# A change to a kernel

A Trainium2 kernel in Tile. Each change is traced through the code before it is run; then its result is given, and at the end why.

## The inputs

From the reference program:

~~~python
D_MODEL = 1024
BATCH = 1
SEQ = 256
DEPTH = 1
N_HEADS_A = 8
HEAD_DIM = 64
WIDTH_A = N_HEADS_A * HEAD_DIM
IDX_HEADS = 8
IDX_DIM = 64
TOPK_MAX = 256
N_HEADS_B = 8
WIDTH_B = N_HEADS_B * HEAD_DIM
N_BUCKETS = 32
MAX_DISTANCE = 128
PEER_HEADS = 8
N_KEYS = 128
N_EXPERTS = N_KEYS * N_KEYS
PEER_QDIM = 256
PEER_HALF = PEER_QDIM // 2
PEER_TOPK = 16
Q_BLOCK = 128
TOK_CHUNK = 128
EPS = 1e-6
IN_SPLIT_SIZES = (WIDTH_A, WIDTH_A, WIDTH_A,
                  IDX_HEADS * IDX_DIM, IDX_DIM, IDX_HEADS,
                  WIDTH_B, WIDTH_B, WIDTH_B,
                  D_MODEL, D_MODEL)
IN_WIDTH = 3 * WIDTH_A + IDX_HEADS * IDX_DIM + IDX_DIM + IDX_HEADS + 3 * WIDTH_B + 2 * D_MODEL
MEM_LEN = 256
CONV_CH = D_MODEL // 4
MOBA_WIDTH = D_MODEL // 2
N_MOBA_HEADS = MOBA_WIDTH // HEAD_DIM
GLA_WIDTH = D_MODEL // 4
N_GLA_HEADS = 4
GLA_DV = GLA_WIDTH // N_GLA_HEADS
GLA_DK = GLA_DV // 2
GLA_KEY_WIDTH = N_GLA_HEADS * GLA_DK
GLA_GATE_RANK = 16
GLA_CHUNK = 64
def setup_inputs(seed=0):
    out = dict(first_inputs(seed))
    for name, value in second_inputs(seed + 1).items():
        if name != "x":
            out[name + "_2"] = value
    return out
def setup_inputs(seed=0):
    import zlib
    import numpy as np
    out = dict(_drawn_inputs(seed))
    spreads = {}
    factors = {'b_ada': 3.869,
     'norm1_g': 3.13,
     'norm2_g': 2.907,
     'sc_conv_b_2': 6.102,
     'gla_b_gate_2': 8.0,
     'gla_norm_g_2': 4.015,
     'norm_xattn_g_2': 8.0,
     'norm_mem_g_2': 7.302,
     'ffn_conv_b_2': 23.552,
     'norm_ffn_g_2': 8.0}
    for name, (base, spread) in spreads.items():
        noise = np.random.default_rng([zlib.crc32(name.encode()), seed]).standard_normal(out[name].shape)
        drawn = base * np.exp(spread * noise) if base else spread * noise
        out[name] = __import__('jax').numpy.asarray(drawn.astype(out[name].dtype))
    for name, factor in factors.items():
        out[name] = (out[name] * factor).astype(out[name].dtype)
    return out
~~~

## The kernel

This version passes the check below. Parts that the changes do not touch are left out, as marked.

~~~python
import math
from contextlib import ExitStack
import numpy as np
import concourse.bass as bass
import concourse.tile as tile
from concourse import mybir
FT = mybir.dt.float32
FR = mybir.dt.float32r
BF = mybir.dt.bfloat16
U32 = mybir.dt.uint32
AF = mybir.ActivationFunctionType
OP = mybir.AluOpType
AX = mybir.AxisListType
PSUM = bass.MemoryType.PSUM
DRAM = bass.MemoryType.DRAM
T = 256
D = 1024
KT = 8
EPS = 1e-6
NEG = -3.0e38
TAKEN = -3.4e38
ORDER = "awawawawwawawawa"
STICKS = "01ggg0gg1g20gg1g3g2g3gg2gg3"
SPLIT = 4
FIRST = 2
N_PRE = (33, 37, 40)
ROUTE_PER = (1, 1, 2)
class Scratch:
    def __init__(self, flat):
        self.flat, self.at, self.names = flat, 0, {}
    def tile(self, shape, dtype, name=None, tag=None, bufs=1):
        key = (name, tuple(shape))
        views = self.names.setdefault(key, [])
        if len(views) < bufs:
            n = int(np.prod(shape[1:]))
            v = self.flat[:shape[0], self.at:self.at + n]
            self.at += n
            assert self.at <= self.flat.shape[1]
            if len(shape) == 3:
                v = v.rearrange("p (a b) -> p a b", b=shape[2])
            elif len(shape) == 4:
                v = v.rearrange("p (a b c) -> p a b c", b=shape[2], c=shape[3])
            views.append(v if dtype == FT else v.bitcast(dtype))
        else:
            views.append(views.pop(0))
        return views[-1]
class Turns:
    def __init__(self, scratch, turns):
        self.scratch, self.turns = scratch, turns
    def tile(self, shape, dtype, name=None, tag=None, bufs=None):
        return self.scratch.tile(shape, dtype, name="w_" + name, bufs=bufs or self.turns)
class Net:
    def __init__(self, ctx, tc, ap, dbg=None):
        self.ctx = ctx
        self.tc, self.nc, self.ap, self.dbg = tc, tc.nc, ap, dbg or (lambda *a: None)
        self.const = ctx.enter_context(tc.tile_pool(name="const", bufs=1))
        self.raw = ctx.enter_context(tc.tile_pool(name="raw", bufs=4))
        self.split_p = ctx.enter_context(tc.tile_pool(name="split", bufs=3))
        self.psp = ctx.enter_context(tc.tile_pool(name="ps", bufs=2, space=PSUM))
        self.hnp = ctx.enter_context(tc.tile_pool(name="hnp", bufs=1, side="right"))
        self.dram = ctx.enter_context(tc.tile_pool(name="dram", bufs=1, space=DRAM))
    def ps(self, shape, tag="mm"):
        return self.psp.tile(shape, FT, name="ps_" + tag, tag=tag, bufs={"acc": 4, "mm": 2, "sm": 2}[tag])
    def weights(self, src, eng="v", hl=None, behind=None):
        nc = self.nc
        raw = self.raw.tile([128, 1024], FT, name="wraw")
        nc.sync.dma_start(raw, src)
        h, l = hl or [self.split_p.tile([128, 1024], FR, name=n) for n in ("wh", "wl")]
        nc.scalar.activation(h, raw, AF.Copy)
        with self.tc.issue_after(behind.ins) if behind else ExitStack():
            (nc.vector if eng == "v" else nc.gpsimd).tensor_tensor(l, raw, h.bitcast(FT), op=OP.subtract)
        return h, l
    def hi_lo(self, name):
        return [self.hnp.tile([128, KT, T], FR, name=f"{name}{i}", tag=f"hn{i}") for i in range(2)]
    def split(self, h, l, src, chunk=512):
        nc = self.nc
        n = 1
        for s in src.shape[1:]:
            n *= s
        if len(src.shape) == 3:
            step = max(1, chunk // src.shape[2])
            for i in range(0, src.shape[1], step):
# ... lines 83 to 88 left out
    def split_scaled(self, h, l, src, g):
        nc = self.nc
        nc.scalar.activation(h, src, AF.Copy, scale=g)
        self.last_low = nc.vector.scalar_tensor_tensor(l, src, g, h.bitcast(FT), op0=OP.mult, op1=OP.subtract)
    def mm3(self, out, a, b, first, last, **kw):
        mm = self.nc.tensor.matmul
        mm(out, a[0], b[0], start=first, stop=False, **kw)
        mm(out, a[0], b[1], start=False, stop=False, **kw)
        self.last_mm = mm(out, a[1], b[0], start=False, stop=last, **kw)
    def fm_block(self, w, x, kts=KT, off=0, out=None):
        ps = self.ps([128, T]) if out is None else out
        for k in range(kts):
            o = off + k * 128
            self.mm3(ps, (w[0][:, o:o + 128], w[1][:, o:o + 128]), (x[0][:, k, :], x[1][:, k, :]),
                     k == 0, k == kts - 1)
        return ps
    def tm_block(self, src, x, ncol, engs, consume):
        per = 1024 // ncol
        ps = [self.ps([128, ncol], "acc") for _ in range(2)]
        for c in range(KT // per):
            w = self.weights(src[c], engs[c % 2])
            for i in range(per):
                k = c * per + i
                for tb in range(2):
                    t = slice(tb * 128, tb * 128 + 128)
                    self.mm3(ps[tb], (x[0][:, k, t], x[1][:, k, t]),
                             (w[0][:, i * ncol:(i + 1) * ncol], w[1][:, i * ncol:(i + 1) * ncol]),
                             k == 0, k == KT - 1)
        for tb in range(2):
            consume(tb, ps[tb])
    def exp_ln_table(self, after):
        with self.tc.issue_after(after.ins):
            i = self.nc.scalar.add_instruction(mybir.InstLoadActFuncSet(
                act_func_set_id=6, name=self.nc.get_next_instruction_name(), engine=mybir.EngineType.Activation))
        return i.ins
    def rsqrt(self, pool, out, ms, shape):
        nc = self.nc
        r = pool.tile(shape, FT, name="rs_r")
        with self.tc.issue_after(self.table):
            nc.scalar.activation(r, ms, AF.Ln)
            self.last_exp = nc.scalar.activation(r, r, AF.Exp, scale=-0.5)
        t = pool.tile(shape, FT, name="rs_t")
        nc.vector.tensor_mul(t, r, r)
        nc.vector.tensor_mul(t, t, ms)
        nc.vector.tensor_scalar(t, t, -0.5, 1.5, op0=OP.mult, op1=OP.add)
        nc.vector.tensor_mul(out, r, t)
    def squares(self, pool, tot, x, j, eng=None):
        nc = self.nc
        sq = pool.tile([128, T], FT, name="sq", bufs=4 if eng else 2) if j else tot
        nc.scalar.activation(sq, x[:, j], AF.Square)
        if j:
            (eng or nc.vector).tensor_tensor(tot, tot, sq, op=OP.add)
    def square_sum(self, tot):
        ps = self.ps([128, 2], "sm")
        for tb in range(2):
            self.last_sum = self.nc.tensor.matmul(ps[:, tb:tb + 1], tot[:, tb * 128:tb * 128 + 128],
                                                  self.ones[:, :1], start=True, stop=True)
        return ps
    def rstd(self, pool, ps):
        ms = pool.tile([128, 2], FT, name="ms")
        self.nc.vector.tensor_scalar(ms, ps, 1.0 / D, EPS, op0=OP.mult, op1=OP.add)
        r = pool.tile([128, 2], FT, name="rcol")
        self.rsqrt(pool, r, ms, [128, 2])
        return r
    def spread(self, pool, rc, name):
        nc = self.nc
        r = pool.tile([128, T], FT, name=name)
        dg = pool.tile([128, 2, 128], FT, name="diag")
        ps = self.ps([128, 2, 128], "sm")
        for tb in range(2):
            nc.vector.tensor_scalar(dg[:, tb], self.ident, rc[:, tb:tb + 1], None, op0=OP.mult)
            self.last_sum = nc.tensor.matmul(ps[:, tb], self.ones, dg[:, tb], start=True, stop=True)
        nc.scalar.activation(r, ps.rearrange("p a b -> p (a b)"), AF.Copy)
        return r
    def all_squares(self, pool, x, name):
        tot = pool.tile([128, T], FT, name=name)
        for j in range(KT):
            self.squares(pool, tot, x, j)
        return tot
    def constants(self):
        nc, c = self.nc, self.const
        self.relx = c.tile([128, 256], FT, name="relx")
        nc.gpsimd.iota(self.relx, pattern=[[1, 256]], base=-128, channel_multiplier=-1,
                       allow_small_or_imprecise_dtypes=True)
        diag = self.relx[:, 128:256]
        self.ident = c.tile([128, 128], FT, name="ident")
        nc.vector.tensor_scalar(self.ident, diag, 0.0, None, op0=OP.is_equal)
        self.ones = c.tile([128, 128], FT, name="ones")
        nc.vector.memset(self.ones, 1.0)
        self.io128 = c.tile([128, 128], FT, name="io128")
        nc.gpsimd.iota(self.io128, pattern=[[1, 128]], base=0, channel_multiplier=0,
                       allow_small_or_imprecise_dtypes=True)
        self.vecs = c.tile([128, 7, 8], FT, name="vecs")
        self.b_ada = c.tile([128, 48], FT, name="b_ada")
        self.mod = c.tile([128, 48], FT, name="mod")
        self.gs = c.tile([128, 2, 8], FT, name="gs")
    def load_cond(self, pool):
        nc = self.nc
        row = pool.tile([1, D], FT, name="crow")
        nc.sync.dma_start(row, self.ap["c"])
        self.cond = pool.tile([128, D], FT, name="cond")
        for z in range(2):
            cs = slice(512 * z, 512 * z + 512)
            ps = self.ps([128, 512], "mm")
            nc.tensor.matmul(ps, self.ones[0:1, :], row[:, cs], start=True, stop=True)
            self.last_act = nc.scalar.activation(self.cond[:, cs], ps, AF.Silu)
        self.condd = self.dram.tile([1, D], FT, name="condd")
        nc.scalar.dma_start(self.condd, self.cond[0:1, :])
    def ada_one(self, pool, j, w=None):
        nc = self.nc
        if w is None:
            w = self.raw.tile([128, D], FT, name="wraw")
        nc.sync.dma_start(w, self.ap["w_ada"][j])
        junk = pool.tile([128, D], FT, name="junk")
        self.last_ada = nc.vector.scalar_tensor_tensor(junk, w, 1.0, self.cond, op0=OP.mult, op1=OP.mult,
                                                       accum_out=self.mod[:, j:j + 1])
    def ada_end(self, j0, j1):
        self.nc.vector.tensor_add(self.mod[:, j0:j1], self.mod[:, j0:j1], self.b_ada[:, j0:j1])
    def adaln(self, pool, y, r):
        nc = self.nc
        hl = self.hi_lo("hn2")
        for k in range(KT):
            z = pool.tile([128, T], FT, name="hn", tag="yt", bufs=2)
            nc.vector.tensor_mul(z, y[:, k], r)
            shift = self.mod[:, 24 + k:25 + k]
            nc.scalar.activation(hl[0][:, k], z, AF.Identity, bias=shift)
            nc.vector.scalar_tensor_tensor(hl[1][:, k], z, shift, hl[0][:, k].bitcast(FT), op0=OP.add, op1=OP.subtract)
        return hl
    def first_mixer(self):
        nc, tc, ap = self.nc, self.tc, self.ap
        with ExitStack() as es:
            x1 = es.enter_context(tc.tile_pool(name="x1", bufs=1, side="right"))
            x = self.x = x1.tile([128, KT, T], FT, name="x")
            P = es.enter_context(tc.tile_pool(name="m1", bufs=1))
            A = es.enter_context(tc.tile_pool(name="m1a", bufs=1))
            self.cm = P.tile([128, 256], FT, name="cm")
            nc.vector.tensor_scalar(self.cm, self.relx, 0.0, NEG, op0=OP.is_gt, op1=OP.mult)
            self.lower = P.tile([128, 128], FT, name="lower")
            nc.vector.tensor_scalar(self.lower, self.relx[:, 128:], 0.0, None, op0=OP.is_lt)
            self.upper = P.tile([128, 128], FT, name="upper")
            nc.vector.tensor_scalar(self.upper, self.relx[:, 128:], 0.0, None, op0=OP.is_gt)
            self.load_cond(A)
            sq = P.tile([128, KT, T], FT, name="sqs", tag="bias1")
            for k in range(0, KT, 2):
                nc.sync.dma_start(x[:, k:k + 2], ap["x"][:, k:k + 2])
                nc.scalar.activation(sq[:, k:k + 2], x[:, k:k + 2], AF.Square)
# ... lines 235 to 242 left out
            r = P.tile([128, T], FT, name="rstd")
            n1 = Scratch(P.tile([128, 3 * T], FT, name="norm1", tag="kx"))
            ms = n1.tile([128, T], FT, name="ms")
            with tc.issue_after(pair.ins):
                self.ada_one(A, 8)
            with tc.issue_after(self.last_ada.ins):
                mean = nc.vector.tensor_scalar(ms, ps, 1.0 / D, EPS, op0=OP.mult, op1=OP.add)
            with tc.issue_after(mean.ins):
                self.ada_one(A, 0)
            with tc.issue_after(self.last_ada.ins):
                self.rsqrt(n1, r, ms, [128, T])
            bg = P.tile([128, KT], FT, name="bg")
            nc.vector.scalar_tensor_tensor(bg, self.b_ada[:, 8:16], 1.0, self.vecs[:, 0], op0=OP.add, op1=OP.mult)
            xr = P.tile([128, KT, T], FT, name="xr", tag="sga")
            for k in range(0, KT, 2):
                nc.gpsimd.tensor_tensor(xr[:, k:k + 2], x[:, k:k + 2], r[:, None, :].to_broadcast([128, 2, T]),
                                        op=OP.mult)
            hn = self.hi_lo("hn0")
            qi = P.tile([128, 4, T], FT, name="qi", tag="qx")
            ki = P.tile([128, T], FT, name="ki")
            wiT = P.tile([128, T], FT, name="wiT")
            ka = P.tile([128, 4, T], FT, name="ka", tag="kx")
            spare = [P.tile([128, 2, D], FR, name=f"w0{i}", tag=t) for i, t in enumerate(("pT0", "hm1"))]
            spare = [[t[:, i] for t in spare] for i in range(2)]
            spare += [[P.tile([128, D], FR, name="w0" + t, tag=t) for t in ts]
                      for ts in (("pT1", "bias0"), ("ya0", "ya1"), ("yb0", "yb1"), ("va", "vb"))]
            first = []
            def first_block():
                i = len(first)
                w = self.weights(ap["w_in"][i], "g", spare.pop() if spare else None)
                first.append((w, self.ps([128, T], "acc" if i < 4 else "mm" if i < 6 else "sm")))
                for k in range(known):
                    first_product(i, k)
            def first_product(i, k):
                w, ps = first[i]
                o = slice(k * 128, k * 128 + 128)
                self.mm3(ps, (w[0][:, o], w[1][:, o]), (hn[0][:, k], hn[1][:, k]), k == 0, k == KT - 1)
            known = 0
            low = None
            for e in ORDER:
                if e == "w":
                    first_block()
                    continue
                k = known
                if k:
                    self.ada_one(A, 8 + k)
                    if low:
                        low()
                    self.ada_one(A, k)
# ... lines 292 to 294 left out
                y = P.tile([128, T], FT, name="y1", bufs=2)
                for t in (hn[0][:, k], y):
                    nc.scalar.activation(t, xr[:, k], AF.Identity, scale=self.gs[:, 0, k:k + 1],
                                         bias=self.mod[:, k:k + 1])
                nc.vector.tensor_tensor(hn[1][:, k], y, hn[0][:, k].bitcast(FT), op=OP.subtract)
                for i in range(len(first)):
                    first_product(i, k)
                known += 1
            for i, (w, ps) in enumerate(first):
# ... lines 304 to 311 left out
            W = es.enter_context(tc.tile_pool(name="m1w", bufs=2))
            wsrc = ap["w_in"]
            nb = [8]
            todo = list(range(16, 40))
            def behind():
                if todo:
                    self.ada_one(A, todo.pop(0))
            def blk():
                w = self.weights(wsrc[nb[0]], "g")
                nb[0] += 1
                if nb[0] > 17:
                    behind()
                return self.fm_block(w, hn)
            def fm(name, n, scale=1.0):
                t = P.tile([128, n, T], FT, name=name, tag=name[0] + "x")
                for j in range(n):
                    self.last_copy = nc.scalar.activation(t[:, j], blk(), AF.Copy, scale=scale)
                return t
            def tm(name):
                t = P.tile([128, 2, 512], FT, name=name)
                self.tm_block(wsrc[nb[0]:nb[0] + 4], hn, 512, "gg",
                              lambda tb, ps: nc.scalar.activation(t[:, tb], ps, AF.Copy))
                nb[0] += 4
                return t
            wi = P.tile([128, 2, 8], FT, name="wi")
# ... lines 337 to 340 left out
            with tc.issue_after(qi_last.ins):
                bk = P.tile([32, 384], FT, name="bk")
                nc.scalar.dma_start(bk, ap["bucket"])
                rb = P.tile([32, 8], FT, name="rb")
# ... lines 345 to 347 left out
                rr = P.tile([8, 384], FT, name="rr")
                nc.vector.tensor_copy(rr, ps[:8])
                line = self.dram.tile([8, 384], FT, name="line")[:, :]
                nc.scalar.dma_start(line, rr)
                rows = self.dram.tile([128, 8 * 384], FT, name="rows")[:, :]
                nc.scalar.dma_start(rows, bass.AP(tensor=line.tensor, offset=line.offset, ap=[[0, 128], [1, 8 * 384]]))
                bias = []
                for tb in range(2):
                    n = 128 * (tb + 1)
                    b = P.tile([128, 8, n], FT, name=f"bias{tb}")
                    nc.scalar.dma_start(b, bass.AP(tensor=rows.tensor, offset=rows.offset + 255 - 128 * tb,
                                                   ap=[[8 * 384 - 1, 128], [384, 8], [1, n]]))
                    bias.append(b)
            sel = []
            for tb in range(2):
                n = 128 * (tb + 1)
                cm = self.cm[:, 256 - n:]
                acc = P.tile([128, n], FT, name=f"acc{tb}")
                def add(h0, ps):
                    rel = W.tile([128, 512], FT, name="rel")
                    nh = ps.shape[1]
                    rv = rel[:, :nh * n].rearrange("p (a b) -> p a b", b=n)
                    nc.scalar.activation(rv, ps, AF.Relu)
                    for i in range(nh):
                        h = h0 + 2 * i
                        nc.vector.scalar_tensor_tensor(acc, rv[:, i], wi[:, tb, h:h + 1], cm if h == 0 else acc,
                                                       op0=OP.mult, op1=OP.add)
                self.scores(qi, ki, tb, n, slice(0, 4), add)
                m8 = W.tile([128, 8], FT, name="m8")
# ... lines 377 to 380 left out
                nc.vector.tensor_add(acc, acc, cm)
                sel.append(acc)
            self.dbg("sel1", sel[1])
            nc.scalar.activation(ka[:, 3], blk(), AF.Copy)
            qa = fm("qa", 4)
            va = tm("va")
            def dsa(tb, lg, hs, ps):
                d = lg[:, hs]
                nc.vector.scalar_tensor_tensor(d, ps, 0.125, d, op0=OP.mult, op1=OP.add)
                nc.vector.tensor_add(d, d, sel[tb][:, None, :].to_broadcast(list(ps.shape)))
                return d
            steps = self.probs(P, qa, ka, 8, True, bias, dsa)
# ... lines 393 to 395 left out
            ya = [P.tile([128, 4, T], FR, name=f"ya{i}") for i in range(2)]
# ... lines 397 to 399 left out
            yb = [P.tile([128, 4, T], FR, name=f"yb{i}") for i in range(2)]
            sg = [P.tile([128, 8, T], FT, name=nm) for nm in ("sga", "sgb")]
# ... lines 402 to 420 left out
            for j2 in range(4):
                wa = self.weights(ap["w_proj"][2 * j2], "g")
                wb = self.weights(ap["w_proj"][2 * j2 + 1])
                for i in range(2):
                    j = 2 * j2 + i
                    pa = self.fm_block(wa, ya, 4, i * 512)
                    m = W.tile([128, T], FT, name="m")
                    nc.vector.tensor_mul(m, pa, sg[0][:, j])
                    pb = self.fm_block(wb, yb, 4, i * 512)
                    m2 = W.tile([128, T], FT, name="m2")
# ... lines 431 to 433 left out
            tot = P.tile([128, T], FT, name="tot")
            gs = self.gs[:, 1]
            nc.vector.scalar_tensor_tensor(gs, self.mod[:, 32:40], 1.0, self.vecs[:, 1], op0=OP.add, op1=OP.mult)
            y2 = P.tile([128, KT, T], FT, name="y2", tag="sga")
            for j in range(8):
                ps = self.fm_block(self.weights(ap["w_out"][j]), mg)
                nc.vector.scalar_tensor_tensor(x[:, j], ps, self.mod[:, 16 + j:17 + j], x[:, j],
                                               op0=OP.mult, op1=OP.add)
# ... lines 442 to 444 left out
            self.xd = self.dram.tile([128, KT, T], FT, name="xd")
# ... lines 446 to 449 left out
    def scores(self, q, k, tb, n, pairs, consume):
        per = min(512 // n, pairs.stop - pairs.start)
        for g in range(pairs.start, pairs.stop, per):
            pss = [self.ps([128, per, n], "acc") for _ in range(2)]
            for i in range(per):
                for p in range(2):
                    s = slice(64 * p, 64 * p + 64)
                    kk = k[s, g + i, :n] if len(k.shape) == 3 else k[s, :n]
                    self.nc.tensor.matmul(pss[p][:, i], q[s, g + i, tb * 128:tb * 128 + 128], kk, start=True, stop=True)
            for p in range(2):
                consume(2 * g + p, pss[p])
    def probs(self, P, q, k, H, causal, lgs, logits, scale=None, ready=None):
        nc = self.nc
        dst = (P.tile([128, H, T], FT, name="pT0"), P.tile([128, H, 128 if causal else T], FT, name="pT1"))
        todo = []
        sts = [P.tile([128, 3, H], FT, name=f"st{tb}") for tb in range(2)]
        def group(tb, h0, ps):
# ... lines 467 to 482 left out
            if ready is None:
                todo.append((tb, hs))
            elif h0 % 2:
                todo.append((tb, slice(h0 - 1, h0 + 1)))
        for g in [slice(0, H // 2)] if ready is None else [slice(i, i + 1) for i in range(H // 2)]:
            if ready is not None:
# ... lines 489 to 492 left out
        for z, (tb, hs) in enumerate(todo):
            lg = lgs[tb]
            sbs = lg.shape[2] // 128
            hl = range(H)[hs]
            t = self.ps([128, sbs, len(hl), 128], "sm" if ready is None or z % 2 == 0 else "mm")
            for sb in range(sbs):
                for i, h in enumerate(hl):
# ... lines 500 to 507 left out
    def attend(self, W, y, pT, v, H, scale=None):
# ... lines 509 to 511 left out
        for hp in range(H // 2):
            ps = self.ps([128, T], "sm")
            for p in range(2):
                h = 2 * hp + p
                s = slice(64 * p, 64 * p + 64)
                nc.tensor.matmul(ps[s], v[:, 0, 64 * h:64 * h + 64], p0[:, h], start=True, stop=False,
                                 skip_group_check=True)
                nc.tensor.matmul(ps[s, off:], v[:, 1, 64 * h:64 * h + 64], p1[:, h], start=False, stop=True,
                                 skip_group_check=True)
            self.split(y[0][:, hp], y[1][:, hp], ps)
    def stick(self, W, hp, qb, kb, vb, yb):
        nc = self.nc
        zs = []
        for p in range(2):
# ... lines 526 to 528 left out
            self.last_mm = nc.tensor.matmul(z[:, 256:], kb[s, hp, 128:], qb[s, hp, 128:], start=True, stop=True)
            zs.append(z)
        yield
        az = W.tile([128, 2, 384], FT, name="az")
        lb = W.tile([128, 2, 384], FT, name="lb")
        l1 = W.tile([128, 2, 384], FT, name="l1")
# ... lines 535 to 541 left out
        def diag(t):
            return t.rearrange("q p (a b) -> q p a b", b=128)[:, :, 0::2, :]
        up = self.upper[:, None, None, :].to_broadcast([128, 2, 2, 128])
        nc.vector.tensor_mul(diag(l1), diag(l1), up)
        yield
        pss = []
        for p in range(2):
            ps = self.ps([128, 384], "sm")
            nc.tensor.matmul(ps, self.lower, l1[:, p], start=True, stop=False, skip_group_check=True)
            self.last_mm = nc.tensor.matmul(ps[:, 128:256], self.ones, l1[:, p, 256:], start=False, stop=True,
                                            skip_group_check=True)
            pss.append(ps)
        yield
        for p in range(2):
# ... lines 556 to 559 left out
        ps = self.ps([128, T], "sm")
        for p in range(2):
            s = slice(64 * p, 64 * p + 64)
            h = 2 * hp + p
            nc.tensor.matmul(ps[s], vb[:, 0, 64 * h:64 * h + 64], lb[:, p, :256], start=True, stop=False,
                             skip_group_check=True)
            self.last_mm = nc.tensor.matmul(ps[s, 128:], vb[:, 1, 64 * h:64 * h + 64], lb[:, p, 256:], start=False,
                                            stop=True, skip_group_check=True)
        yield
        self.split(yb[0][:, hp], yb[1][:, hp], ps)
    def peer(self):
        nc, tc, ap = self.nc, self.tc, self.ap
        hn = self.hn2
        P = self.ctx.enter_context(tc.tile_pool(name="p1", bufs=1))
        with ExitStack() as es:
            W = es.enter_context(tc.tile_pool(name="p1w", bufs=2))
            big = P.tile([128, 128, T], FT, name="big")
            flat = big.rearrange("p a b -> p (a b)")
            tail = Scratch(flat[:, 16384:])
            def carve(name, *shape, dtype=FT):
                return tail.tile([128, *shape], dtype, name=name)
            q = carve("q", 16, T)
            sk = carve("sk", 16, 128)
            nc.scalar.dma_start(sk, ap["sub_keys"])
            ws = [self.weights(ap["peer_wq"][j], "g") for j in range(FIRST)]
            pss = [self.ps([128, T], "acc") for _ in range(FIRST)]
            for k in range(KT):
                o = slice(k * 128, k * 128 + 128)
                for ps, w in zip(pss, ws):
                    self.mm3(ps, (w[0][:, o], w[1][:, o]), (hn[0][:, k], hn[1][:, k]), k == 0, k == KT - 1)
            for j in range(16):
                ps = pss[j] if j < FIRST else self.fm_block(self.weights(ap["peer_wq"][j]), hn)
                nc.scalar.activation(q[:, j], ps, AF.Copy)
            io = self.io128
            iB = [P.tile([128, T], BF, name=f"iB{c}") for c in range(2)]
            gB = [P.tile([128, T], BF, name=f"gB{z}") for z in range(3)]
            io4 = P.tile([128, 128, 4], BF, name="io4")
            nc.gpsimd.tensor_copy(io4, io[:, :, None].to_broadcast([128, 128, 4]))
            s_all = [carve(f"s{tb}", 16, 128) for tb in range(2)]
            cand = carve("cand", 8, 16, 16)
# ... lines 600 to 608 left out
            def topk(tb):
# ... lines 610 to 624 left out
                v4 = v16.rearrange("p (h c) k -> p h c k", c=2)
                nc.vector.tensor_tensor(cand, v4[:, :, 0, :, None].to_broadcast([128, 8, 16, 16]),
                                        v4[:, :, 1, None, :].to_broadcast([128, 8, 16, 16]), op=OP.add)
                cf = cand.rearrange("p h a b -> p h (a b)")
                for h in range(8):
# ... lines 630 to 640 left out
                for c in range(2):
                    nc.vector.tensor_tensor(eq, io[:, None, :16].to_broadcast([128, 128, 16]),
                                            pf[:, c, :, None].to_broadcast([128, 128, 16]), op=OP.is_equal)
                    nc.vector.tensor_tensor(prod.rearrange("p (h k) j -> p h k j", h=8),
                                            eq.rearrange("p (h k) j -> p h k j", h=8),
                                            i16f[:, :, c, None, :].to_broadcast([128, 8, 16, 16]), op=OP.mult)
                    nc.vector.tensor_reduce(ie[:, c], prod, axis=AX.X, op=OP.add)
                g = ie[:, 2].rearrange("p (h k) -> p h k", h=8)
                nc.vector.tensor_tensor(g, top, top[:, :, 0:1].to_broadcast([128, 8, 16]), op=OP.subtract)
            def exps():
                with tc.issue_after(self.last_act.ins):
                    for ie in ies:
                        nc.scalar.activation(ie[:, 2], ie[:, 2], AF.Exp)
            def gates(tb):
                ie = ies[tb]
                g = ie[:, 2].rearrange("p (h k) -> p h k", h=8)
                st = P.tile([128, 8], FT, name="gst")
# ... lines 658 to 672 left out
            def u_block(e, t, eng):
                ps = self.fm_block(self.weights(ap["peer_u"][e], eng), hn, out=self.ps([128, T], ("mm", "acc", "acc")[e % 3]))
                if t:
                    g = W.tile([128, T], FT, name="gelu", bufs=1)
                    self.last_act = nc.scalar.activation(g[:, :t], ps[:, :t], AF.Gelu)
                    nc.vector.tensor_mul(big[:, e, :t], big[:, e, :t], g[:, :t])
                if t < T:
                    self.last_act = nc.scalar.activation(big[:, e, t:], ps[:, t:], AF.Gelu)
            def route(t, n):
                shape = [128, 2, 128, 4]
                def spread(x, t):
                    x = x[:, t:t + 8].rearrange("p (g t) -> p g t", t=4)
                    return x[:, :, None, :].to_broadcast(shape)
                def onehot(name, a, x, op):
                    o = W.tile(shape, BF, name=name)
                    nc.vector.tensor_tensor(o, a, spread(x, t), op=op)
                    return o
# ... lines 690 to 721 left out
            def v_coef(e):
                c = W.tile([128, 2, T], FR, name="c", tag=("oa", "ob0", "ob1")[e % 3])
                self.split(c[:, 0], c[:, 1], big[:, e])
                return c
            def v_part(e, j, c, w):
                self.mm3(acc[j // 2][:, j % 2], (w[0][:, 128 * j:128 * j + 128], w[1][:, 128 * j:128 * j + 128]),
                         (c[:, 0], c[:, 1]), e == 0 and j % 2 == 0, e == 127, skip_group_check=True)
            for e in range(126):
                if e == 64:
                    self.cond = late.tile([128, D], FT, name="cond")
# ... lines 732 to 734 left out
                    x = self.x = late.tile([128, KT, T], FT, name="x")
# ... lines 736 to 738 left out
                if e == 96:
                    self.ada_end(40, 48)
                    g23 = late.tile([128, 2, 8], FT, name="g23")
                    nc.vector.tensor_mul(g23[:, 0], self.vecs[:, 2], self.vecs[:, 3])
                    nc.vector.tensor_mul(g23[:, 1], g23[:, 0], self.mod[:, 40:48])
                    xg = self.xg = late.tile([128, KT, T], FT, name="xg")
# ... lines 745 to 763 left out
    def xg_split(self, pool, x, g, name, tag=None):
        nc = self.nc
        hl = [pool.tile([128, KT, T], FR, name=f"{name}{i}", tag=tag[i] if tag else f"{name}{i}") for i in range(2)]
        for k in range(0, KT, 2):
            y = pool.tile([128, 2, T], FT, name="xgt", tag="yt", bufs=2)
            for i in range(2):
                nc.vector.tensor_scalar(y[:, i], x[:, k + i], self.vecs[:, g, k + i:k + i + 1], None, op0=OP.mult)
            self.split(hl[0][:, k:k + 2], hl[1][:, k:k + 2], y)
        return hl
    def second_mixer(self):
# ... lines 774 to 776 left out
        kv = self.late.tile([128, 4, T], FT, name="memkv")
# ... lines 778 to 780 left out
        P = self.late
        W = Turns(P, 2)
# ... lines 783 to 786 left out
        def load():
            i = nb[0]
            nb[0] += 1
            return self.weights(wsrc[i], "g"), i
        def project(behind=None):
            w, i = load()
            ps = self.ps([128, T], ("mm", "acc", "acc")[i % 3])
            with tc.issue_after(behind.ins) if behind else ExitStack():
                return self.fm_block(w, hl, out=ps)
# ... lines 796 to 798 left out
        t = [P.tile([128, T], FT, name=f"t{i}") for i in range(2)]
        fg2 = P.tile([128, 8], FT, name="fg2")
        nc.vector.tensor_mul(fg2, self.vecs[:, 2], self.vecs[:, 2])
        for j in range(KT):
            sq = W.tile([128, T], FT, name="sq", bufs=3)
# ... lines 804 to 810 left out
        m1 = P.tile([128, 2], FT, name="ms1")
        m2 = P.tile([128, 2], FT, name="ms2")
        rc = P.tile([128, 2], FT, name="rc3")
        rc1 = P.tile([128, 2], FT, name="rc1")
# ... lines 815 to 822 left out
        r8 = P.tile([128, 2, T], FT, name="r8")
        nc.vector.tensor_scalar(r8[:, 0], r, 0.125, None, op0=OP.mult)
        nc.vector.tensor_scalar(r8[:, 1], r, 32 ** -0.5, None, op0=OP.mult)
        def blk(dst, rs):
            ps = ahead.pop(0) if ahead else project()
            nc.vector.tensor_mul(dst, ps[:dst.shape[0]], rs[:dst.shape[0]])
        def fm(name, n, rs):
            t = P.tile([128, n, T], FT, name=name)
            for j in range(n):
                blk(t[:, j], rs)
            return t
        def tm(name):
            t = P.tile([128, 2, 512], FT, name=name)
            self.tm_block(wsrc[nb[0]:nb[0] + 4], hl, 512, "gg",
                          lambda tb, ps: nc.scalar.activation(t[:, tb], ps, AF.Identity, scale=rc[:, tb:tb + 1]))
            nb[0] += 4
            return t
        relm = P.tile([128, 256], FT, name="relm")
        nc.vector.tensor_scalar(relm, self.relx, 0.0, -1.0e30, op0=OP.is_gt, op1=OP.mult)
        nc.vector.tensor_add(relm, relm, self.relx)
        Y = es.enter_context(tc.tile_pool(name="m2y", bufs=1))
        y = [Y.tile([128, KT, T], FR, name=f"y2{i}") for i in range(2)]
        lr = P.tile([16, T], FT, name="lr")
# ... lines 846 to 852 left out
        k = P.tile([128, 4, T], FT, name="mk")
# ... lines 854 to 858 left out
        def moba(tb, lg, hs, ps):
            n = lg.shape[2]
            for i, h in enumerate(range(hs.start, hs.stop, 2)):
                nc.vector.scalar_tensor_tensor(lg[:, h], relm[:, 256 - n:], 2.0 ** -(h + 1), ps[:, i],
                                               op0=OP.mult, op1=OP.add)
            return lg[:, hs]
        steps = self.probs(P, q, k, 8, True, [P.tile([128, 8, 128 * (tb + 1)], FT, name=f"mlg{tb}") for tb in range(2)],
# ... lines 866 to 872 left out
        cw = P.tile([128, 2, 4], FT, name="cw")
        nc.scalar.dma_start(cw, ap["sc_conv"])
        V = Turns(Scratch(self.xg.rearrange("p a b -> p (a b)")), 2)
        for j in range(2):
            ub = V.tile([128, T + 2], FT, name="ub")
            cc = V.tile([128, T], FT, name="cc")
# ... lines 879 to 883 left out
            cbt = V.tile([128, T], FT, name="cbt")
# ... lines 885 to 896 left out
    def conv(self, out, ub, w):
        nc = self.nc
        nc.vector.tensor_scalar(out, ub[:, 0:T], w[:, 0:1], w[:, 3:4], op0=OP.mult, op1=OP.add)
        for j in (1, 2):
            nc.vector.scalar_tensor_tensor(out, ub[:, j:j + T], w[:, j:j + 1], out, op0=OP.mult, op1=OP.add)
    def gla(self, P, W, y, lr, gq, gk):
        nc, ap = self.nc, self.ap
        L = Scratch(P.flat[:, :2 * D])
        gw = P.tile([16, 128], FT, name="gw")
        nc.scalar.dma_start(gw, ap["gla_w"])
        gb = P.tile([128, 1], FT, name="gb")
        nc.scalar.dma_start(gb, ap["gla_b"])
        gn = P.tile([128, 64], FT, name="gn")
        nc.scalar.dma_start(gn, bass.AP(tensor=ap["gla_g"].tensor, offset=ap["gla_g"].offset, ap=[[0, 128], [1, 64]]))
        ps = self.ps([128, T], "sm")
        nc.tensor.matmul(ps, gw, lr, start=True, stop=True)
        az = P.tile([128, T], FT, name="gaz")
        b = P.tile([128, T], FT, name="gcum")
        nc.scalar.activation(az, ps, AF.Abs, bias=gb)
        nc.scalar.activation(az, az, AF.Exp, scale=-1.0)
        nc.scalar.activation(az, az, AF.Ln, bias=1.0)
        nc.vector.tensor_scalar(b, ps, gb, 0.0, op0=OP.add, op1=OP.min)
        nc.vector.tensor_sub(az, b, az)
        keep = P.tile([128, T], FT, name="gkeep")
# ... lines 921 to 924 left out
        eb = P.tile([128, T], FT, name="geb")
        qd = P.tile([128, T], FT, name="gqd")
        kd = P.tile([128, T], FT, name="gkd")
        ke = P.tile([128, T], FT, name="gke")
        nc.scalar.activation(eb, b, AF.Exp, scale=i16)
        nc.scalar.activation(kd, b, AF.Exp, scale=-i16)
        bl = P.tile([128, 4], FT, name="gbl")
# ... lines 932 to 939 left out
        ps = self.ps([128, 2, 128], "sm")
        for tb in range(2):
            nc.tensor.transpose(ps[:, tb], ke[:, tb * 128:tb * 128 + 128], self.ident)
        keT = P.tile([128, 2, 128], FT, name="gkeT")
        nc.vector.tensor_copy(keT, ps)
        S = []
        for n in range(3):
# ... lines 947 to 949 left out
            s = P.tile([128, T], FT, name=f"gS{n}")
# ... lines 951 to 959 left out
        msk = P.tile([128, 64], FT, name="gmask")
        nc.vector.tensor_scalar(msk[:64], self.relx[:64, 128:192], 0.0, None, op0=OP.is_ge)
        nc.vector.tensor_scalar(msk[64:], self.relx[64:, 192:256], 0.0, None, op0=OP.is_ge)
        at = P.tile([128, 2, 4, 64], FT, name="gat")
# ... lines 964 to 987 left out
        sq = L.tile([128, 8, 64], FT, name="gsq")
        pov = po.rearrange("p a h e -> p (a h) e")
        nc.scalar.activation(sq, pov, AF.Square)
        ms = P.tile([128, 8], FT, name="gms")
        nc.vector.tensor_reduce(ms, sq, axis=AX.X, op=OP.add)
        nc.vector.tensor_scalar(ms, ms, 1.0 / 64, EPS, op0=OP.mult, op1=OP.add)
        rs = P.tile([128, 8], FT, name="grs")
        self.rsqrt(P, rs, ms, [128, 8])
        o = L.tile([128, 8, 64], FT, name="go")
        nc.vector.tensor_tensor(o, pov, rs[:, :, None].to_broadcast([128, 8, 64]), op=OP.mult)
        nc.vector.tensor_tensor(o, o, gn[:, None, :].to_broadcast([128, 8, 64]), op=OP.mult)
        sg = L.tile([128, 2, 256], FT, name="gsg")
# ... lines 1000 to 1007 left out
        ps = self.ps([128, 2, T], "sm")
# ... lines 1009 to 1013 left out
    def mem_prep(self, P):
        nc, ap = self.nc, self.ap
        mem = P.tile([128, KT, T], FT, name="mem", tag="bias1")
        nc.scalar.dma_start(mem, ap["mem"])
        rc = P.tile([128, 2], FT, name="mrc")
        nc.vector.tensor_copy(rc, self.rstd(P, self.square_sum(self.all_squares(P, mem, "tot"))))
        hl = self.xg_split(P, mem, 5, "hm", ("pT0", "hm1"))
        return hl, self.spread(P, rc, "mrstd"), rc
    def mem_kv(self, P, mem):
        nc, ap = self.nc, self.ap
        hl, r, rc = mem
        k = P.tile([128, 2, T], FT, name="mk0", tag="qx")
        v = P.tile([128, 2, T], FT, name="mv0", tag="kx")
# ... lines 1027 to 1031 left out
        self.kvd = self.dram.tile([2, 128, 2, T], FT, name="kvd")
        nc.scalar.dma_start(self.kvd[0], k)
        nc.scalar.dma_start(self.kvd[1], v)
    def next_norm(self):
        return self.hi_lo("nh"), self.norms.tile([128, T], FT, name="nt")
    def add_norm(self, x, j, ps, g, hl, tot, eng=None):
        nc, N = self.nc, self.norms
        nc.vector.tensor_add(x[:, j], ps, x[:, j])
        self.split_scaled(hl[0][:, j], hl[1][:, j], x[:, j], self.vecs[:, g, j:j + 1])
        self.squares(N, tot, x, j, eng)
    def xattn(self):
        nc, tc, ap = self.nc, self.tc, self.ap
        x = self.x
        P = Scratch(self.late.flat[:, 8208:16384])
        W = Turns(P, 2)
        hl, tot = self.h4
        q = P.tile([128, 2, T], FT, name="xq")
        ws = [self.weights(ap["xq"][j], "g") for j in range(2)]
        nrc = P.tile([128, 2, 2], FT, name="nrc")
        def ready(j):
            with tc.issue_after(self.last_sum.ins) if j else ExitStack():
                ps = self.fm_block(ws[j], hl)
            nc.vector.tensor_copy(q[:, j], ps)
            if j == 0:
                rc = self.rstd(P, self.square_sum(tot))
                nc.vector.tensor_scalar(nrc[:, 0], rc, 0.125, None, op0=OP.mult)
                nc.vector.tensor_scalar(nrc[:, 1], rc, -0.125, None, op0=OP.mult)
        *_, p = self.probs(P, q, self.mk, 4, False, [P.tile([128, 4, T], FT, name=f"xlg{tb}") for tb in range(2)],
                           lambda tb, lg, hs, ps: ps, nrc, ready)
        Y = self.fr = self.ctx.enter_context(tc.tile_pool(name="fr", bufs=3))
        y = [Y.tile([128, 2, T], FR, name=f"xy{i}", bufs=1) for i in range(2)]
# ... lines 1063 to 1070 left out
    def ffn(self):
        nc, tc, ap = self.nc, self.tc, self.ap
        x = self.x
        NB = 22
        P = Scratch(self.late.flat[:, 16384:])
        W = Turns(P, 3)
        Y = self.fr
        hl, tot = self.h5
        cw = P.tile([128, 2 * NB, 4], FT, name="fcw")
        nc.scalar.dma_start(cw, ap["ffn_conv"])
        fg = P.tile([128, D], FT, name="fg")
        nc.scalar.dma_start(fg, bass.AP(tensor=ap["final_g2"].tensor, offset=ap["final_g2"].offset,
                                        ap=[[0, 128], [1, D]]))
        xt = P.tile([128, 2, D], FT, name="xt")
        ubs = []
        for i in range(4):
            ub = P.tile([128, T + 2], FT, name=f"fub{i}")
# ... lines 1088 to 1090 left out
        def product(i, z, tag, behind=None):
            w = self.weights(ap["ffn_up"][2 * i + z], "vg"[z ^ (i < 2)], behind=behind)
            return self.fm_block(w, hl, out=self.ps([128, T], tag))
        def up(i, early=()):
            uc = []
            for z in range(2):
# ... lines 1097 to 1099 left out
                o = W.tile([128, T], FT, name=f"fo{z}")
                self.conv(o, ub, cw[:, 2 * i + z])
                uc.append(o)
            s = W.tile([128, T], FT, name="fs")
            self.last_act = nc.scalar.activation(s, uc[0], AF.Silu)
            nc.vector.tensor_mul(s, s, uc[1])
            c = [Y.tile([128, T], FR, name=f"fc{z}") for z in range(2)]
            self.split(c[0], c[1], s)
            return c
        def down(i, c, w, tb, z):
            K = 64 if i == NB - 1 else 128
            t = slice(tb * 128, tb * 128 + 128)
            cs = slice(512 * z, 512 * z + 512)
            self.mm3(acc[tb][z], (c[0][:K, t], c[1][:K, t]), (w[0][:K, cs], w[1][:K, cs]), i == 0, i == NB - 1)
        def transpose_x(tb):
            for j0 in range(0, 8, 4):
                ps = self.ps([128, 4, 128], "sm")
                for j in range(4):
                    nc.tensor.transpose(ps[:, j], x[:, j0 + j, tb * 128:tb * 128 + 128], self.ident)
                nc.scalar.activation(xt[:, tb, j0 * 128:j0 * 128 + 512], ps.rearrange("p a b -> p (a b)"), AF.Copy)
# ... lines 1120 to 1137 left out
        xf = P.tile([128, 2, D], FT, name="xf")
        for tb in range(2):
            ss = W.tile([128, 4], FT, name="oss")
            for z in range(2):
# ... lines 1142 to 1145 left out
                jk = W.tile([128, 512], FT, name="ojk")
# ... lines 1147 to 1158 left out
    def run(self):
        self.constants()
        self.first_mixer()
        self.peer()
        self.second_mixer()
        self.xattn()
        self.ffn()
def _fm(w, cols):
    k = w.shape[0] // 128
    b = w[:, cols].reshape(k, 128, len(cols) // 128, 128)
    return b.transpose(2, 1, 0, 3).reshape(len(cols) // 128, 128, k * 128)
def _tm(w, cols):
    per = 1024 // len(cols)
    b = w[:, cols].reshape(8 // per, per, 128, len(cols))
    return b.transpose(0, 2, 1, 3).reshape(8 // per, 128, 1024)
def _col(v):
    return v.reshape(-1, 128).T
def _bucket():
    n = np.clip(255 - np.arange(384), 0, None)
    nf = np.maximum(n, 1).astype(np.float32)
    large = 16 + (np.log(nf / np.float32(16)) / np.float32(math.log(128 / 16)) * np.float32(16)).astype(np.int32)
    b = np.where(n < 16, n, np.minimum(large, 31))
    return (np.arange(32)[:, None] == b[None, :]).astype(np.float32)
# ... lines 1182 to 1233 left out
def kernel(**inputs):
    import concourse.bacc as bacc
    from concourse.bass_utils import run_bass_kernel_spmd
    arrays = prepare(inputs)
    nc = bacc.Bacc("TRN2", target_bir_lowering=False, num_devices=1)
    ap = {k: nc.dram_tensor(f"in_{k}_dram", a.shape, mybir.dt.from_np(a.dtype), kind="ExternalInput").ap()
          for k, a in arrays.items()}
    ap["out"] = nc.dram_tensor("out_0_dram", (T, D), FT, kind="ExternalOutput").ap()
    with tile.TileContext(nc) as tc, ExitStack() as ctx:
        Net(ctx, tc, ap).run()
    r = run_bass_kernel_spmd(nc, [{f"in_{k}_dram": a for k, a in arrays.items()}], core_ids=[0])
    return r.results[0]["out_0_dram"].reshape(1, T, D)
~~~

## The check

Each version is built for the chip and then run in the instruction-level simulator with its race detector on. The run must end, and the outputs must be finite and agree with the reference within bounds. A version can fail by a data race, a semaphore race, a deadlock, NaN or inf, wrong values, a read of memory that it has not written, or a refusal by the build. The simulator fills memory that was never written with NaN and refuses most reads of bytes that still belong to an earlier tile. Tile gives a tile its slot at its first write; tiles of one tag take their slots in the order in which the code first writes them, while other ready work may be reordered; a deadlock over slots is found when the kernel is built.

## Change 1, to the kernel above

~~~diff
--- before.py
+++ after.py
@@ -19,7 +19,9 @@
 EPS = 1e-6
 NEG = -3.0e38
 TAKEN = -3.4e38
-ORDER = "awawawawwawawawa"
+ORDER = "wawawawawwawawaa"
+LOWS = "gvgvgvgv"
+N_XR = 1
 STICKS = "01ggg0gg1g20gg1g3g2g3gg2gg3"
 SPLIT = 4
 FIRST = 2
@@ -243,20 +245,20 @@
             r = P.tile([128, T], FT, name="rstd")
             n1 = Scratch(P.tile([128, 3 * T], FT, name="norm1", tag="kx"))
             ms = n1.tile([128, T], FT, name="ms")
+            rows = Scratch(P.tile([128, 2 * D], FT, name="ada0", tag="sgb"))
+            def ada_row(j):
+                self.ada_one(A, j, rows.tile([128, D], FT, name="ada", bufs=2))
             with tc.issue_after(pair.ins):
-                self.ada_one(A, 8)
+                ada_row(8)
             with tc.issue_after(self.last_ada.ins):
                 mean = nc.vector.tensor_scalar(ms, ps, 1.0 / D, EPS, op0=OP.mult, op1=OP.add)
             with tc.issue_after(mean.ins):
-                self.ada_one(A, 0)
+                ada_row(0)
             with tc.issue_after(self.last_ada.ins):
                 self.rsqrt(n1, r, ms, [128, T])
             bg = P.tile([128, KT], FT, name="bg")
             nc.vector.scalar_tensor_tensor(bg, self.b_ada[:, 8:16], 1.0, self.vecs[:, 0], op0=OP.add, op1=OP.mult)
             xr = P.tile([128, KT, T], FT, name="xr", tag="sga")
-            for k in range(0, KT, 2):
-                nc.gpsimd.tensor_tensor(xr[:, k:k + 2], x[:, k:k + 2], r[:, None, :].to_broadcast([128, 2, T]),
-                                        op=OP.mult)
             hn = self.hi_lo("hn0")
             qi = P.tile([128, 4, T], FT, name="qi", tag="qx")
             ki = P.tile([128, T], FT, name="ki")
@@ -269,26 +271,41 @@
             first = []
             def first_block():
                 i = len(first)
-                w = self.weights(ap["w_in"][i], "g", spare.pop() if spare else None)
+                w = self.weights(ap["w_in"][i], LOWS[i], spare.pop() if spare else None)
                 first.append((w, self.ps([128, T], "acc" if i < 4 else "mm" if i < 6 else "sm")))
                 for k in range(known):
-                    first_product(i, k)
-            def first_product(i, k):
+                    first_product(i, k, 0)
+                    lows.append((i, k))
+            def first_product(i, k, low):
                 w, ps = first[i]
                 o = slice(k * 128, k * 128 + 128)
-                self.mm3(ps, (w[0][:, o], w[1][:, o]), (hn[0][:, k], hn[1][:, k]), k == 0, k == KT - 1)
+                if low:
+                    nc.tensor.matmul(ps, w[1][:, o], hn[0][:, k], start=False, stop=k == KT - 1)
+                else:
+                    for j in range(2):
+                        nc.tensor.matmul(ps, w[0][:, o], hn[j][:, k], start=k + j == 0, stop=False)
             known = 0
-            low = None
+            lows = []
+            def flush():
+                for i, k in lows:
+                    first_product(i, k, 1)
+                lows.clear()
             for e in ORDER:
                 if e == "w":
                     first_block()
+                    if len(first) == N_XR:
+                        for k in range(0, KT, 2):
+                            self.last_xr = nc.gpsimd.tensor_tensor(xr[:, k:k + 2], x[:, k:k + 2], r[:, None, :].to_broadcast([128, 2, T]),
+                                                    op=OP.mult)
                     continue
                 k = known
                 if k:
-                    self.ada_one(A, 8 + k)
-                    if low:
-                        low()
-                    self.ada_one(A, k)
+                    if k == 2:
+                        rows = Scratch(P.tile([128, 2 * D], FT, name="ada1", tag="bias1"))
+                    if k == 4:
+                        rows = Scratch(P.tile([128, 2 * D], FT, name="ada2", tag="sgb"))
+                    ada_row(8 + k)
+                    ada_row(k)
                 self.ada_end(k, k + 1)
                 nc.vector.scalar_tensor_tensor(self.gs[:, 0, k:k + 1], self.mod[:, 8 + k:9 + k], self.vecs[:, 0, k:k + 1],
                                                bg[:, k:k + 1], op0=OP.mult, op1=OP.add)
@@ -297,9 +314,13 @@
                     nc.scalar.activation(t, xr[:, k], AF.Identity, scale=self.gs[:, 0, k:k + 1],
                                          bias=self.mod[:, k:k + 1])
                 nc.vector.tensor_tensor(hn[1][:, k], y, hn[0][:, k].bitcast(FT), op=OP.subtract)
+                flush()
                 for i in range(len(first)):
-                    first_product(i, k)
+                    first_product(i, k, 0)
+                for i in range(len(first)):
+                    first_product(i, k, 1)
                 known += 1
+            flush()
             for i, (w, ps) in enumerate(first):
                 if i < 4:
                     qi_last = nc.scalar.activation(qi[:, i], ps, AF.Copy)
~~~

### Trace

1. The diff, hunk by hunk.
 - Constants: `ORDER` becomes "wawawawawwawawaa"; `LOWS` and `N_XR` are new.
 - Norm section: `rows`, a Scratch over `ada0` (tag "sgb", [128, 2048] fp32); `ada_row` passes a view as `w` to `ada_one`; the four gpsimd `xr` products leave this place.
 - First-block section: the low-half engine comes from `LOWS[i]`; `first_product` gains `low`, with a `lows` list and `flush`; the `xr` products sit after block 0; `ada1` (tag "bias1") and `ada2` (tag "sgb") replace `rows` at k == 2 and k == 4.
 - Last hunk: flush, the two half products, then a second pass of low products, and a closing flush. PSUM tags are unchanged.

2. Letter counts. The new `ORDER` is w a w a w a w a w w a w a w a a, giving w at indices 0, 2, 4, 6, 8, 9, 11, 13 (eight) and a at 1, 3, 5, 7, 10, 12, 14, 15 (eight). The old string also has eight of each. `LOWS` has eight letters, so `LOWS[7]` exists. Blocks 0 to 3 take "acc", 4 and 5 "mm", 6 and 7 "sm", matching the 4, 2 and 2 buffers. `spare` holds 2 + 4 = 6 pairs; blocks 6 and 7 use `split_p`, as the conditional allows.

3. Is `xr` written before it is read? The readers are `nc.scalar.activation(t, xr[:, k], AF.Identity, ...)` in an "a" step. The first letter is "w": `first_block` makes `len(first)` 1, equal to `N_XR`, and k = 0, 2, 4, 6 write all eight columns. The test is true only once. The operands `x` and `r` precede it in code, since `rsqrt` for `r` is issued in the norm section. The operands are in SBUF on gpsimd, which is legal, and the tracked write orders the scalar reads.

4. Scratch views. With bufs=2, key ("ada", (128, 1024)): call one takes [0:1024], call two [1024:2048], so `at` reaches 2048 and the assert holds against 2048. Call three enters the else branch and rotates to the first view. Trips: `ada_row(8)` view 0, `ada_row(0)` view 1; at k=1, 9 and 1 reuse them; at k=2 the new `ada1` takes 10 and 2, then 11 and 3 at k=3; at k=4 `ada2` takes 12 and 4; the last trip, k=7, uses 15 and 7. The DMA at k=1 overwrites view 0 that `scalar_tensor_tensor(junk, w, ...)` read; both are accesses to the same tile, so the WAR dependency is recorded.

5. Name binding. `ada_row` reads `rows` at call time. The assignments at k == 2 and k == 4 lie in `first_mixer` itself, so they rebind the variable that the closure sees. Later `rows = self.dram.tile(...)` rebinds it too, but no printed `ada_row` call follows; `behind` calls `self.ada_one(A, ...)` with `w` None and takes "wraw". Then who writes each row? `nc.sync.dma_start(w, ...)` stands outside the `if`, so the passed view is filled before the vector read.

6. Slots. Tag "bias1" holds in printed order `sqs`, `ada1`, the real `bias1`, then `mem`; `sgb` holds `ada0`, `ada2`, then `sg[1]`. Could `ada1` wait for ever on `sqs`? The readers of `sq` feed the square sum and thus `ps` and `mean`; its use in lines 235 to 242 is left out, but those lines precede `mean` and cannot depend on rows 10 or later. `ada2` waits for the vector reads of rows 8, 0, 9 and 1, all earlier. No edge points from earlier work to a later row, so no cycle shows. Sizes: 2048 fp32 is 8 KiB; `sqs` is 8 × 256 and `sg[1]` 8 × 256, the same size, so no slot grows.

7. Accumulation, the riskiest arithmetic. Does each (i, k) get its three products once? Block 0 starts with known = 0, so no lows; at each "a" it gets (0,k,0) and then (0,k,1). Block 1 starts with known = 1: (1,0,0) at once and (1,0) in `lows`; the next "a" flushes (1,0,1) before (1,1,0). Blocks 4 and 5 are made at indices 8 and 9 with known = 4: eight pairs in `lows`, flushed at index 10, and then k = 4. Block 7 is made at index 13 with known = 6, flushed at index 14. The final "a" (k = 7) finds `lows` empty. None is lost and, as `flush` clears, none doubles.

8. Flags. `start=k + j == 0` is true only for w[0]·hn[0] at k = 0. Is that first in its bank? For block 0 it is the first matmul of the first "a"; for later blocks the k loop begins at 0 and the lows come later. `stop` is true only for (i,7,1), issued after (i,7,0) in the second loop, hence last. The Trainium skill's PSUM page says `first_mm` clears bits over the whole bank for the quadrants written; each block's tile is padded to its own bank and eight blocks use eight banks, so one block's start cannot clear another's partial sum. MATMULs complete in program order on TensorE, by the Trainium skill's TensorE page, so interleaving over banks is harmless. The three products match `mm3`; only the order of fp32 sums moves.

9. Engines. `weights` with "v" runs `nc.vector.tensor_tensor` on `l`, `raw` and `h.bitcast(FT)`, the form already used for `wb`. Removing `low` removes a call that never ran in the printed code, as it stayed None. The neighbours on Pool are block 0's low half and then `xr`, on unrelated bytes.

10. The `issue_after` blocks. `ada_row(8)` after `pair.ins`, `mean` after `last_ada`, row 0 after `mean`, `rsqrt` after row 0: every edge points back. `first_block` sits outside them. Block 0's Copy beside the Exp and Ln work needs no other set: the Trainium skill's ScalarE page lists copy among the fillers of every set.

11. Weighing. No fault is found on the printed lines. The riskiest new access is the row DMA of `ada1` into the slot of `sqs`, closed by the tag's order and the release after the sum's readers, with `ada2` over `ada0` next, closed the same way. The remaining doubt is the hidden lines that may use these tags. The forecast is a pass.

Verdict before the run: it passes the check (chance of passing: 87 in 100).

### Result

The version passed the check.

## Why change 1 passed

A near version read memory that it had not written, or went out of bounds:

~~~text
RuntimeError: Attempt to read data for sbuf tensor xr_148 (id: 27) accessed memory that's uninitialized
~~~

From that version to this one:

~~~diff
--- before.py
+++ after.py
@@ -20,5 +20,5 @@
 NEG = -3.0e38
 TAKEN = -3.4e38
-ORDER = "wawawawawwawawawa"[1:]
+ORDER = "wawawawawwawawaa"
 LOWS = "gvgvgvgv"
 N_XR = 1
@@ -321,4 +321,5 @@
                     first_product(i, k, 1)
                 known += 1
+            flush()
             for i, (w, ps) in enumerate(first):
                 if i < 4:
~~~

The place most easily broken is the move of the four gpsimd products that write `xr`. They used to run before the loop; now they run only in the "w" branch, under `if len(first) == N_XR:` with `N_XR = 1`. Each "a" letter reads that buffer in `nc.scalar.activation(t, xr[:, k], AF.Identity, ...)`. So the string must put a "w" before its first "a". `ORDER = "wawawawawwawawaa"` does: block 0 makes the length 1, columns 0 to 7 are written, and the first read follows.

The near version sliced a 17-letter string with `[1:]`, giving "awawawawwawawawa", the old order. Its first letter reads `xr[:, 0]` before any product has been traced, so Tile has no earlier write to order the read behind. The message names `xr_148` as uninitialized, which fits exactly. The rule comes from the check: a version can fail by a read of memory that it has not written. The old string was safe in the kernel before the change because there the `xr` products stood ahead of the loop.

The added `flush()` after the loop is not what saved this version. In both strings an "a" follows the last "w", and the flush inside that trip empties `lows`.

The trace in hindsight. The forecast was right. Step 3 decided it: it asked who writes `xr` before the "a" step reads it and closed that with the leading "w" and `N_XR`, the very order the near version lacked. Step 7's pairs recount: blocks 4 and 5 with four known columns give eight lows, block 7 starts at six, and the last trip finds `lows` empty. Step 11 ranked the `ada1` row over `sqs` as riskiest; the pass settles that for the simulator only. Step 6 rested on the left-out square-sum lines and step 9 on the printed lines alone for `low`; the pass agrees with both. Behaviour on a chip: not run.

To carry over. When a buffer's writes move from before a string-driven loop into one branch of it, check that the string reaches that branch before the first letter that reads the buffer.
